# A change to a kernel

A Trainium2 kernel in Tile for eight cores. Each change is traced through the code before it is run; then its result is given, and at the end why.

## The inputs

From the reference program:

~~~python
D_MODEL = 1024
BATCH = 1
SEQ = 256
DEPTH = 2
GRID_W = 64
CTX_LEN = 256
NA_HEAD_DIM = 64
NA_WIDTH = D_MODEL // 2
NA_HEADS = NA_WIDTH // NA_HEAD_DIM
NA_KH = 8
NA_KW = 16
HG_KEY_DIM = 128
HG_WIDTH = D_MODEL // 2
HG_HEADS = HG_WIDTH // HG_KEY_DIM
HG_CHUNK = 16
EVEN_SPLITS = (NA_WIDTH, NA_WIDTH, NA_WIDTH, HG_WIDTH, HG_WIDTH, HG_WIDTH, HG_WIDTH, HG_WIDTH)
EVEN_CUTS = tuple(sum(EVEN_SPLITS[:i + 1]) for i in range(len(EVEN_SPLITS) - 1))
EVEN_IN = sum(EVEN_SPLITS)
EVEN_MIX = NA_WIDTH + HG_WIDTH
RET_QK_DIM = 256
RET_HEADS = D_MODEL // RET_QK_DIM
RET_V_DIM = 2 * RET_QK_DIM
RET_QK_W = RET_HEADS * RET_QK_DIM
RET_V_W = RET_HEADS * RET_V_DIM
RET_CHUNK = 128
ODD_CUTS = (RET_QK_W, 2 * RET_QK_W, 2 * RET_QK_W + RET_V_W)
ODD_IN = 2 * RET_QK_W + 2 * RET_V_W
FFN_DIM = 2816
N_EXPERTS = 8
TOP_K = 2
EXPERT_DIM = 3584
ROPE_BASE = 10000.0
LN_EPS = 1e-5
NORM_EPS = 1e-6
N_EVEN = (DEPTH + 1) // 2
N_ODD = DEPTH // 2
ALPHA = (2 * DEPTH) ** 0.25
def setup_float32(seed: int = 0) -> dict:
    key = jax.random.key(0)
    keys = iter(jax.random.split(key, 32))
    def nrm(shape, scale):
        return jax.random.normal(next(keys), shape, F32) * scale
    d = D_MODEL
    decay0 = jnp.log1p(-jnp.exp2(-5.0 - jnp.arange(RET_HEADS, dtype=F32)))
    return {
        'x': nrm((BATCH, SEQ, d), 1.0),
        'c': nrm((BATCH, d), 1.0),
        'ctx': nrm((BATCH, CTX_LEN, d), 1.0),
        'c_ctx': nrm((d,), 1.0),
        'ada_w': nrm((DEPTH, d, 6 * d), 0.5 * d ** -0.5),
        'ada_b': nrm((DEPTH, 6 * d), 0.02),
        'ln_g': 1.0 + nrm((DEPTH, 2, d), 0.02),
        'ln_b': nrm((DEPTH, 2, d), 0.02),
        'e_w_in': nrm((N_EVEN, d, EVEN_IN), d ** -0.5),
        'e_w_out': nrm((N_EVEN, EVEN_MIX, d), BETA * EVEN_MIX ** -0.5),
        'na_rpb': nrm((N_EVEN, NA_HEADS, 2 * NA_KH - 1, 2 * NA_KW - 1), 0.05),
        'hg_lb_logits': nrm((2, N_EVEN, HG_WIDTH), 0.5),
        'hg_norm_g': 1.0 + nrm((N_EVEN, HG_KEY_DIM), 0.02),
        'ffn_w1': nrm((N_EVEN, d, FFN_DIM), d ** -0.5),
        'ffn_w3': nrm((N_EVEN, d, FFN_DIM), d ** -0.5),
        'ffn_w2': nrm((N_EVEN, FFN_DIM, d), BETA * FFN_DIM ** -0.5),
        'o_w_in': nrm((N_ODD, d, ODD_IN), d ** -0.5),
        'o_w_out': nrm((N_ODD, RET_V_W, d), BETA * RET_V_W ** -0.5),
        'ret_log_decay': decay0 * jax.random.uniform(next(keys), (N_ODD, 2, RET_HEADS), F32, 0.9, 1.1),
        'router_w': nrm((N_ODD, d, N_EXPERTS), d ** -0.5),
        'router_b': nrm((N_ODD, N_EXPERTS), 0.01),
        'moe_w1': nrm((N_ODD, N_EXPERTS, d, EXPERT_DIM), d ** -0.5),
        'moe_w3': nrm((N_ODD, N_EXPERTS, d, EXPERT_DIM), d ** -0.5),
        'moe_w2': nrm((N_ODD, N_EXPERTS, EXPERT_DIM, d), BETA * EXPERT_DIM ** -0.5),
    }
def setup_float32(seed=0):
    import zlib
    import numpy as np
    out = dict(_drawn_inputs(seed))
    spreads = {}
    factors = {'ada_b': 4.582, 'na_rpb': 64.0, 'hg_norm_g': 60.893, 'router_b': 41.869}
    for name, (base, spread) in spreads.items():
        noise = np.random.default_rng([zlib.crc32(name.encode()), seed]).standard_normal(out[name].shape)
        drawn = base * np.exp(spread * noise) if base else spread * noise
        out[name] = jnp.asarray(drawn.astype(out[name].dtype))
    for name, factor in factors.items():
        out[name] = (out[name] * factor).astype(out[name].dtype)
    return out
def setup_inputs():
    return {k: jnp.asarray(v).astype(jnp.bfloat16) for k, v in setup_float32(0).items()}
~~~

## The kernel

This version passes the check below. Parts that the changes do not touch are left out, as marked.

~~~python
import numpy as np
import ml_dtypes
import concourse.bass as bass
from concourse import mybir
from contextlib import ExitStack
F32 = mybir.dt.float32
# ... lines 7 to 12 stand in the diff
G8 = [list(range(8))]
ALPHA = 4.0 ** 0.25
LN_EPS = 1e-5
NORM_EPS = 1e-6
DBG = None
DEPTH = 3
NOSYNC = mybir.DependencyInfo(mybir.DependencyClass.NoSync, mybir.DependencyReason.DATA)
SYNC = mybir.DependencyInfo(mybir.DependencyClass.Sync, mybir.DependencyReason.DATA)
def input_shard_spec():
    r8 = ("core_a", "core_b", "hbm")
    return {
        "ada_w": (None, None, r8),
        "na_rpb": (None, r8, None, None),
# ... lines 26 to 34 stand in the diff
    bf = ml_dtypes.bfloat16
    I = np.eye(128, dtype=np.float32)
    J = np.zeros((128, 128), np.float32)
    for b in range(2):
        J[b * 64:(b + 1) * 64, b * 64:(b + 1) * 64] = np.eye(64)[:, ::-1]
    col = np.arange(64)
    cs = np.clip(col - 8, 0, 48)
    win = (col[None, :] >= cs[:, None]) & (col[None, :] < cs[:, None] + 16)
    add = np.where(win, 0.0, -1e30)[::-1].astype(np.float32)
    R = np.zeros((128, 128), np.float32)
    for i in range(64):
        R[64 + i, i] = -1.0
        R[i, 64 + i] = 1.0
    c["ident"] = I.astype(bf)
    c["misc"] = np.concatenate([J, R, np.tile(add, (2, 1))], 1).astype(bf)
    s = np.arange(128)[:, None]
    ms = np.zeros((2, 128, 7, 4, 64), np.uint8)
    for par in range(2):
        for l in range(7):
            h = 1 << l
            t = np.array([x for x in range(128) if (x % (2 * h) >= h) == (par == 0)])[None, :]
            src = (s % (2 * h) < h) == (par == 0)
            ms[par, :, l, :, :] = ((s // (2 * h) == t // (2 * h)) & src)[:, None, :]
    c["lmask"] = ms.reshape(2, 128, 7 * 256)
    tok = np.arange(256)
    inv = 10000.0 ** (-np.arange(64, dtype=np.float64) / 64)
    cosm = np.zeros((128, 2, 256)); sinm = np.zeros((128, 2, 256))
    for k, pos in enumerate((tok // 64, tok % 64)):
        ang = pos[None, :] * np.tile(inv, 2)[:, None]
        cosm[:, k] = np.cos(ang); sinm[:, k] = np.sin(ang)
    c["rope"] = np.concatenate([cosm.reshape(128, 512), sinm.reshape(128, 512)], 1).astype(bf)
# ... lines 66 to 72 stand in the diff
    out = outs[0]
    consts = {k: nc.inline_tensor(v, name="c_" + k) for k, v in _consts().items()}
    pid = nc.partition_id()
    par = pid % 2
    head = pid // 2
    xs, cx = par * (-1) + 1, par
    slot = (xs, cx)
    sh, th = par, par * (-1) + 1
    mm = nc.tensor.matmul
    ds = bass.ds
    def dbg(name, ap):
        if DBG is not None:
            DBG(nc, name, ap)
    def bc(ap, axis, n):
        a = ap.unsqueeze(axis)
        shp_ = list(a.shape)
        shp_[axis] = n
        return a.to_broadcast(shp_)
    streams = iter(range(100))
    def exchange(dst, src, **kw):
        with tc.collective(replica_groups=G8, shared_outs=[dst], sems=1, stream=next(streams)) as cc:
            (recv,) = cc.sems
            cc.remote_dma_broadcast_einops(dst, src, remote_sem=recv, **kw)
            cc.wait_inc(recv, 16, acquire=[dst])
    top = ExitStack()
    P = top.enter_context(tc.tile_pool(name="persist", bufs=1))
    PS = top.enter_context(tc.psum_pool(name="psum", bufs=8))
    W = top.enter_context(tc.tile_pool(name="weights", bufs=1, side="right", reuse_waits="tile"))
    def ps(name, dtype=F32, cols=512):
        return PS.tile([128, cols], dtype, name=name, tag="ps")
    def warm_up(rhs, n):
        p = ps("pw")
        cols = 1
# ... lines 106 to 108 left out
        for _ in range(n):
            mm(p[:, 0:cols], lhsT=ident[0:np_, :], rhs=rhs, start=True, stop=True)
    dma = nc.sync.dma_start
    inflight = []
    gates = []
    def bulk(out, in_):
        d = dma(out=out, in_=in_)
        if len(inflight) >= DEPTH:
            tc.add_manual_dep(d.ins, inflight[-DEPTH].ins.name, SYNC, reason="bounded weight prefetch")
        if inflight:
            tc.add_manual_dep(d.ins, inflight[-1].ins.name, NOSYNC, reason="order of the loads")
        if gates:
            tc.add_manual_dep(d.ins, gates.pop().name, SYNC, reason="exchange first")
            gates.clear()
        inflight.append(d)
    def resume():
        t = P.tile([1, 4], F32, name="mark", tag="mark", bufs=2)
        i = tc.keep_in_program_order(nc.gpsimd.memset(t[:], 0.0))
        gates.append(i.ins)
# ... lines 128 to 131 left out
    A = SA.enter_context(tc.tile_pool(name="mix0", bufs=1, reuse_waits="tile"))
# ... lines 133 to 136 left out
    dma(out=vec_rows[96:104, :], in_=ins["c"].rearrange("o (k p) -> (o k) p", p=128))
    dma2(out=vec_rows[104:112, :], in_=ins["c_ctx"].rearrange("(k p) -> k p", p=128))
    ident = P.tile([128, 128], BF, name="ident")
    dma2(out=ident[:], in_=consts["ident"][:, :])
    dma2(out=vec_rows[0:96, :], in_=ins["ada_b"].rearrange("l (k p) -> (l k) p", p=128))
    DR = top.enter_context(tc.tile_pool(name="dram", bufs=1, space=bass.MemoryType.DRAM))
# ... lines 143 to 145 left out
    dma(out=rp[0:15, 48:79], in_=ins["na_rpb"][0, 0, :, :])
    adaw = [W.tile([128, 8, 768], BF, name=f"adaw{l}", offset=77824 + 12288 * l) for l in range(2)]
    def load_adaw(l):
        for hh in range(4):
            bulk(out=adaw[l][:, 2 * hh:2 * hh + 2, :], in_=ins["ada_w"][l, 256 * hh:256 * hh + 256, :].rearrange("(k p) n -> p k n", p=128))
    load_adaw(0)
    xin = A.tile([128, 2, 2, 1024], BF, name="xin")
    for v, nm in enumerate(("x", "ctx")):
        bulk(out=xin[:, v, :, :], in_=ins[nm][0, :, :].rearrange("(j p) d -> p j d", p=128))
        if v == 0:
            dma(out=scratch[:, :], in_=rp[:])
    win = W.tile([128, 8, 704], BF, name="win", offset=66560)
    ew = ins["e_w_in"]
    def ecols(off, n):
        return ew[0, :, ds(off, n)].rearrange("(k p) n -> p k n", p=128)
    bulk(out=win[:, :, 128:256], in_=ecols(par * 512 + head * 128 + 4 * 512, 128))
    bulk(out=win[:, :, 0:128], in_=ecols(head * 128 + 3 * 512, 128))
    biasR = A.tile([128, 2, 4, 64], BF, name="biasR")
    sc_ap = scratch[:, :]
    for i in range(2):
        for rr in range(2):
            r = 2 * i + rr
            dma(out=biasR[64 * rr:64 * rr + 64, i, :, :],
                 in_=bass.AP(sc_ap.tensor, sc_ap.offset + (7 - r) * 128, [[1, 64], [128, 4], [1, 64]]))
    onesc = P.tile([128, 128], BF, name="onesc")
    nc.vector.memset(onesc[:], 1.0)
    ones = P.tile([128, 128], BF, name="ones")
    nc.gpsimd.memset(ones[:], 1.0 / 1024)
    ones128 = P.tile([128, 128], BF, name="ones128")
    nc.gpsimd.memset(ones128[:], 1.0 / 128)
    ones512 = P.tile([128, 128], BF, name="ones512")
    nc.gpsimd.memset(ones512[:], 1.0 / 512)
    eps5 = P.tile([128, 1], F32, name="eps5")
    nc.vector.memset(eps5[:], LN_EPS)
    eps6 = P.tile([128, 1], F32, name="eps6")
    nc.vector.memset(eps6[:], NORM_EPS)
    def rsqrt(dst, src, eps):
        nc.scalar.activation(dst, src, ACT.Ln, bias=eps[:])
        nc.scalar.activation(dst, dst, ACT.Exp, scale=-0.5)
    ldsel = P.tile([128, 4], F32, name="ldsel")
    D = P.tile([128, 4, 128], BF, name="D")
    distq = P.tile([128, 2, 128], F32, name="distq")
    ropeq = P.tile([128, 2, 256], BF, name="ropeq")
    def own_q(ap, n):
        return ap.rearrange("p (i r s j) -> p (i r) s j", i=n, r=8, s=2)[:, :, ds(par, 1), :].rearrange("p r o j -> p r (o j)")
    def decay_tables():
        tc.keep_in_program_order(nc.gpsimd.tensor_copy(distq.rearrange("p i (r j) -> p (i r) j", j=16), own_q(dist.rearrange("p i t -> p (i t)"), 2)))
        for d in range(2):
            tc.keep_in_program_order(nc.gpsimd.tensor_copy(ldsel[:, d:d + 1], ldb[:, ds(head + 4 * d, 1)]))
        nc.gpsimd.tensor_scalar_mul(ldsel[:, 2:4], ldsel[:, 0:2], 256.0)
        nld = P.tile([128, 1], F32, name="nld")
        nc.gpsimd.tensor_scalar_mul(nld[:], ldsel[:, 1:2], -1.0)
        decs = T.tile([128, 4, 256], F32, name="decs", tag="b4", bufs=6)
# ... lines 199 to 206 left out
        nc.vector.scalar_tensor_tensor(dec[0][:], dv, 0.0, dec[0][:], ALU.is_ge, ALU.mult)
        nc.vector.scalar_tensor_tensor(dec[1][:], dv, 0.0, dec[1][:], ALU.is_le, ALU.mult)
        for a in range(2):
            nc.gpsimd.tensor_tensor(D[:, 2 * a:2 * a + 2, :].rearrange("p a q -> p (a q)"), dec[2 * a][:], dec[2 * a + 1][:], ALU.add)
        for i in range(2):
            tc.keep_in_program_order(nc.gpsimd.tensor_copy(ropeq[:, i, :].rearrange("p (r j) -> p r j", j=16), own_q(rope[:, i, :], 2)))
    vec = P.tile([128, 112], F32, name="vec")
    pv = ps("pv", BF, 1024)
    nc.tensor.transpose(pv[:, 0:112], vec_rows[0:112, :], ident[0:112, 0:112])
    sc = A.tile([128, 8, 2], BF, name="sc")
    nc.scalar.activation(sc[:], pv[:, 96:112].rearrange("p (v k) -> p k v", v=2), ACT.Silu)
# ... lines 218 to 221 left out
    def ada_start(l):
        pa = ps(f"pada{l}")
        for k in range(8):
            for i in range(6):
                mm(pa[:, 2 * i:2 * i + 2], lhsT=adaw[l][:, k, 128 * i:128 * i + 128], rhs=sc[:, k, :],
                   start=(k == 0 and i == 0), stop=(k == 7 and i == 5), skip_group_check=True)
        mine = P.tile([128, 12], F32, name=f"amine{l}")
        nc.vector.tensor_copy(mine[:], pa[:, 0:12])
        every = P.tile([128, 8, 12], F32, name=f"aevery{l}")
# ... lines 231 to 233 left out
    misc = P.tile([128, 320], BF, name="misc")
    dma(out=misc[:], in_=consts["misc"][:, :])
    jblk, rot, winadd = misc[:, 0:128], misc[:, 128:256], misc[:, 256:320]
    for s in range(3):
        bulk(out=win[:, :, 512 + 64 * s:576 + 64 * s], in_=ecols(pid * 64 + s * 512, 64))
    lmask = A.tile([128, 7, 256], U8, name="lmask")
    bulk(out=lmask[:], in_=consts["lmask"][ds(par, 1), :, :].rearrange("o p (l t) -> p (o l) t", l=7))
    bulk(out=win[:, :, 384:512], in_=ecols(head * 128 + 7 * 512, 128))
    bulk(out=win[:, :, 256:384], in_=ecols(head * 128 + 6 * 512, 128))
    xT = A.tile([128, 8, 2, 256], BF, name="xT")
    for v in range(2):
        for j in range(2):
            p1 = ps("ptr", BF, 1024)
            for dt in range(8):
                nc.tensor.transpose(p1[:, 128 * dt:128 * dt + 128], xin[:, v, j, 128 * dt:128 * dt + 128], ident[:])
            for q, cp in enumerate((nc.vector.tensor_copy, nc.scalar.copy)):
                cp(xT[:, 4 * q:4 * q + 4, ds(slot[v], 1), 128 * j:128 * j + 128].rearrange("p t o j -> p t (o j)"),
                   p1[:, 512 * q:512 * q + 512].rearrange("p (q t) -> p q t", q=4))
    xa = []
    for v in range(2):
        t = P.tile([128, 8, 32], F32, name=f"xown{v}")
        nc.gpsimd.tensor_scalar_mul(t[:], xT[:, :, ds(slot[v], 1), ds(pid * 32, 32)].rearrange("p t o j -> p t (o j)"), ALPHA)
        xa.append(t)
    ms = A.tile([128, 2, 8, 2], F32, name="ms")
    for v in range(2):
        nc.vector.tensor_tensor(ms[:, :, :, ds(slot[v], 1)].rearrange("p a t o -> p (a t o)"), e0[:, 0:16, v], vec[:, 0:16], ALU.add)
    m0 = P.tile([128, 6, 8, 2], F32, name="ada0")
    nc.gpsimd.tensor_tensor(m0.rearrange("p a b v -> p (a b) v"), e0, bc(vec[:, 0:48], 2, 2), ALU.add)
    load_adaw(1)
    dma(out=vec_rows2[0:32, :], in_=ins["ln_g"].rearrange("l k (t p) -> (l k t) p", p=128))
    dma(out=vec_rows2[32:64, :], in_=ins["ln_b"].rearrange("l k (t p) -> (l k t) p", p=128))
    dma(out=vec_rows2[64:65, :], in_=ins["hg_norm_g"][:, :])
    wout = W.tile([128, 8, 1024], BF, name="wout", offset=0)
    for hh in range(4):
        bulk(out=wout[:, 2 * hh:2 * hh + 2, :], in_=ins["e_w_out"][0, 256 * hh:256 * hh + 256, :].rearrange("(k p) n -> p k n", p=128))
    rw = P.tile([128, 8, 8], BF, name="rw")
# ... lines 270 to 277 stand in the diff
    bulk(out=rope[:], in_=consts["rope"].rearrange("p (c n) -> p c n", c=2))
    dist = P.tile([128, 2, 256], F32, name="dist")
    bulk(out=dist[:], in_=consts["dist"].rearrange("p (c n) -> p c n", c=2))
    fw1 = W.tile([128, 8, 352], BF, name="fw1", offset=16384)
    fw3 = W.tile([128, 8, 352], BF, name="fw3", offset=22016)
    bulk(out=fw1[:], in_=ins["ffn_w1"][0, :, :].rearrange("(k p) n -> p k n", p=128))
    bulk(out=fw3[:], in_=ins["ffn_w3"][0, :, :].rearrange("(k p) n -> p k n", p=128))
    spots = [102400 + 4096 * i for i in range(4)] + [77824 + 4096 * i for i in range(6)] + [66560, 70656]
    spots += [4096 * i for i in range(4)] + [16384 + 4096 * i for i in range(4)]
    spots += [33792 + 4096 * i for i in range(6)] + [58368, 62464]
    moew = []
# ... lines 289 to 302 stand in the diff
    pw = ps("pw")
    for _ in range(12):
        mm(pw[:, 0:256], lhsT=warm[:, 0:128], rhs=warm[:], start=True, stop=True)
    hn = A.tile([128, 8, 2, 256], BF, name="hn")
    for n in range(16):
        dt, s = n // 2, n % 2
        w, a, b, o = hn[:, dt, s, :], xT[:, dt, s, :], ms[:, 1, dt, s:s + 1], ms[:, 0, dt, s:s + 1]
        if n % 3 == 1:
            nc.scalar.activation(w, a, ACT.Identity, bias=o, scale=b)
        else:
            nc.vector.tensor_scalar(w, a, b, o, ALU.mult, ALU.add)
    def projT(c0, n, name):
        p = ps(name)
        for k in range(8):
            mm(p[0:n, :], lhsT=win[:, k, c0:c0 + n], rhs=hn[:, k, :, :], start=(k == 0), stop=(k == 7))
        return p
    pz = projT(128, 128, "pz")
    f = A.tile([128, 512], F32, name="f")
    ks_ = [A.tile([128, 256], BF, name=f"ks{s}") for s in range(2)]
    nc.scalar.activation(f[:], pz[:], ACT.Sigmoid)
    for s in range(2):
        nc.scalar.activation(ks_[s][:], pz[:, 256 * s:256 * s + 256], ACT.Sigmoid, scale=-1.0)
    pq = projT(0, 128, "pq")
    qq = A.tile([128, 512], BF, name="qq")
    nc.scalar.activation(qq[:], pq[:], ACT.Silu)
    pay = P.tile([128, 8, 3, 64], BF, name="pay")
    last = [None]
    def mmq(*args, **kw):
        last[0] = mm(*args, **kw)
    vv = A.tile([128, 4, 128], BF, name="vv")
    def neighbourhood():
        pqk = ps("pqk")
        for k in range(8):
# ... lines 336 to 338 left out
        for v in range(2):
            nc.scalar.activation(nq[:, 256 * v:256 * v + 256], pqk[0:64, ds(slot[v] * 256, 256)], ACT.Copy, scale=0.125)
            nc.scalar.copy(nk[:, 256 * v:256 * v + 256], pqk[64:128, ds(slot[v] * 256, 256)])
# ... lines 342 to 347 left out
        for v in range(2):
            nc.scalar.activation(pay[:, :, 1, 32 * v:32 * v + 32], pg[:, ds(slot[v] * 256, 256)].rearrange("p (s j) -> p s j", s=8), ACT.Silu)
# ... lines 350 to 352 left out
        nc.gpsimd.tensor_tensor(bias[:], biasR[:], winadd.unsqueeze(1).unsqueeze(1).to_broadcast([128, 2, 4, 64]), ALU.add)
# ... lines 354 to 358 left out
        def score(v, i):
# ... lines 360 to 366 left out
            nc.vector.tensor_reduce(mx[:, u:u + 1], s_[:, 0:nkey], axis=AX.X, op=ALU.max, negate=True)
            nc.scalar.activation(prob[:, v, i, 0:nkey], s_[:, 0:nkey], ACT.Exp, bias=mx[:, u:u + 1], accum_out=sm[:, u:u + 1])
            nc.vector.reciprocal(sm[:, u:u + 1], sm[:, u:u + 1])
# ... lines 370 to 382 left out
        for v in range(2):
            nc.scalar.copy(nv[:, 2 * v:2 * v + 2, ds(par * 64, 64)], pnv[:, ds(slot[v] * 128, 128)].rearrange("p (t n) -> p t n", t=2))
# ... lines 385 to 387 left out
        def turn(v):
            nt = 4 - 2 * v
            for t in range(nt):
                for i in range(2):
                    last[0] = nc.tensor.transpose(pt[v][:, 256 * t + 128 * i:256 * t + 128 * i + 128], prob[:, v, i, 128 * t:128 * t + 128], ident[:])
            nc.scalar.copy(probT[:, 4 - nt:4, 256 * v:256 * v + 256], pt[v][:, 0:256 * nt].rearrange("p (t n) -> p t n", t=nt))
        def mix(v):
# ... lines 395 to 397 left out
            nc.scalar.copy(pay[:, :, 2, 32 * v:32 * v + 32], pna[:, 256 * v:256 * v + 256].rearrange("p (s j) -> p s j", s=8))
# ... lines 399 to 403 left out
        nc.scalar.copy(vv[:], pvv.rearrange("p (t n) -> p t n", t=4))
# ... lines 405 to 422 left out
    for c in range(4):
        mm(p[:, 128 * c:128 * c + 128], lhsT=ks_[c // 2][:, 128 * (c % 2):128 * (c % 2) + 128], rhs=qq[:, 128 * c:128 * c + 128], start=True, stop=True)
    for s in range(2):
        nc.vector.tensor_tensor(qs_[s][:], qq[:, 256 * s:256 * s + 256], f[:, 256 * s:256 * s + 256], ALU.mult)
    nc.vector.tensor_tensor(att[:], p.rearrange("p (c t) -> p c t", c=4), bc(ident[:], 1, 4), ALU.mult)
# ... lines 428 to 430 left out
    for l in range(8):
# ... lines 432 to 437 left out
        order.enter_context(tc.issue_after(last[0].ins))
        for s in range(2):
            if l < 7:
                qv = qs_[s].rearrange("p (c b two h) -> p c b two h", c=2, two=2, h=h)
                for c in range(2):
                    mm(p[:, 128 * s + 64 * c:128 * s + 64 * c + 64], lhsT=ks_[s][:, 128 * c:128 * c + 128],
                       rhs=flat(qv[:, c, :, ds(th, 1), :]), start=True, stop=True)
            else:
                mm(p[:, 128 * s:128 * s + 128], lhsT=ks_[s][:, ds(sh * 128, 128)], rhs=qs_[s][:, ds(th * 128, 128)], start=True, stop=True)
# ... lines 447 to 478 left out
        mm(o_, lhsT=w_, rhs=a_, start=(n == 0), stop=(n == len(av_) - 1), skip_group_check=True)
    for v, cp in enumerate((nc.vector.tensor_copy, nc.scalar.copy)):
# ... lines 481 to 487 left out
    bulk(out=fw2[:, 0:2, :], in_=ins["ffn_w2"][0, 0:256, :].rearrange("(k p) n -> p k n", p=128))
    bulk(out=fw2[0:96, 2, :], in_=ins["ffn_w2"][0, 256:352, :])
# ... lines 490 to 492 left out
        bulk(out=owin[:, :, 256 * s:256 * s + 256], in_=ow[0, :, ds(off, 256)].rearrange("(k p) n -> p k n", p=128))
# ... lines 494 to 508 left out
    T = ST.enter_context(tc.tile_pool(name="tmp", bufs=1, reuse_waits="tile"))
    def fold(m, ps_, pc, l, name, nv_):
        g2 = P.tile([128, 8, nv_], F32, name=f"g2{name}")
        b2 = P.tile([128, 8, nv_], F32, name=f"b2{name}")
        s1 = m[:, pc, :, 0:nv_]
# ... lines 514 to 521 left out
    tri = P.tile([128, 128], BF, name="tri")
# ... lines 523 to 547 left out
    def layer_norm(y, gate, xo, l, g2, b2, name, on_dve=False):
# ... lines 549 to 577 left out
        for eng, t0, t1 in ((nc.gpsimd, 5, 8), (nc.vector, 0, 5)):
# ... lines 579 to 586 left out
    py = ps("py")
# ... lines 588 to 602 left out
        bulk(out=wo[:, 2 * hh:2 * hh + 2, :], in_=ins["o_w_out"][0, ds(head * 512 + 256 * hh, 256), :].rearrange("(k p) n -> p k n", p=128))
# ... lines 604 to 612 left out
    def ffn_up(v):
        last_mm = None
        aT = T.tile([128, 3, 256], BF, name=f"aT{v}", tag="aT", bufs=2)
        for mt, msz in enumerate((128, 128, 96)):
# ... lines 617 to 622 left out
            nc.vector.tensor_tensor(aT[0:msz, mt, :], sg[0:msz, :], p[0:msz, 256:512], ALU.mult)
        return aT, last_mm
    def ffn_down(v, aT):
        pay2 = T.tile([128, 8, 8, 32], BF, name=f"pay2{v}", tag="b4", bufs=6)
        for dp in range(4):
            p = ps("pf2")
            for i in range(2):
                dt = 2 * dp + i
                for k, ksz in enumerate((128, 128, 96)):
                    mm(p[:, 256 * i:256 * i + 256], lhsT=fw2[0:ksz, k, 128 * dt:128 * dt + 128], rhs=aT[0:ksz, k, :], start=(k == 0), stop=(k == 2))
            nc.vector.tensor_scalar_mul(pay2[:, :, 2 * dp, :], p[:, 0:256].rearrange("p (s j) -> p s j", s=8), m0[:, 5, 2 * dp, v:v + 1])
            nc.scalar.activation(pay2[:, :, 2 * dp + 1, :], p[:, 256:512].rearrange("p (s j) -> p s j", s=8), ACT.Copy, scale=m0[:, 5, 2 * dp + 1, v:v + 1])
        rx2 = T.tile([128, 8, 8, 32], BF, name=f"rx2{v}", tag="b4", bufs=6)
# ... lines 636 to 638 left out
    def ffn_norm(v, rx2):
        py2 = ps("py2")
        for r in range(8):
            mm(py2[:, 0:256], lhsT=ident[:], rhs=rx2[:, r, :, :], start=(r == 0), stop=(r == 7))
        zr, h2 = layer_norm(py2[:, 0:256].rearrange("p (t j) -> p t j", t=8), None, xa[v], 1, g2b[:, :, v], b2b[:, :, v], f"b{v}", on_dve=(v == 0))
        zrs.append(zr)
        h_ = T.tile([128, 8, 8, 32], BF, name=f"hall2{v}", tag="b4", bufs=6)
        exchange(h_[:], h2[:], repeat="R p t f -> S p t R f")
        hall2r.append(h_)
        hall2.append(h_.rearrange("p t r j -> p t (r j)"))
    rxs = [ffn_down(0, ffn_up(0)[0])]
    resume()
    moe_load(4)
    aT1, last_mm = ffn_up(1)
    with tc.issue_after(last_mm.ins):
        ffn_norm(0, rxs[0])
    rxs.append(ffn_down(1, aT1))
    warm_up(aT1[0:96].rearrange("p a t -> p (a t)")[:, 0:512], 8)
    resume()
    moe_load(2)
# ... lines 659 to 662 left out
    moe_load(8)
    qtok = hall2r[0].rearrange("p t r (s j) -> p t r s j", s=2)
    def qrhs(k):
        return qtok[:, k, :, ds(par, 1), :].rearrange("p r o j -> p r (o j)")
    def keys(v, name):
        p = ps(name)
        for i in range(2):
            for k in range(8):
                mm(p[:, 256 * i:256 * i + 256], lhsT=owin[:, k, 256 + 128 * i:384 + 128 * i], rhs=hall2[v][:, k, :], start=(k == 0), stop=(k == 7))
        return p
    def rotary(src, n, cs, name):
        pr = ps("prot")
        for i in range(2):
            mm(pr[:, n * i:n * i + n], lhsT=rot, rhs=src[:, i, :], start=True, stop=True)
        t1 = T.tile([128, 2 * n], F32, name=f"t1{name}", tag="f2", bufs=3)
        t2 = T.tile([128, 2 * n], F32, name=f"t2{name}", tag="f2", bufs=3)
        nc.gpsimd.tensor_tensor(t1[:], src.rearrange("p i n -> p (i n)"), cs[:, 0, :], ALU.mult)
        nc.vector.tensor_tensor(t2[:], pr[:, 0:2 * n], cs[:, 1, :], ALU.mult)
        r_ = T.tile([128, 2, n], BF, name=f"rt{name}")
        nc.vector.tensor_tensor(r_.rearrange("p i n -> p (i n)"), t1[:], t2[:], ALU.add)
        return r_
    vb = T.tile([128, 4, 512], BF, name="vb", tag="b4", bufs=6)
    def values(v):
        for j in range(2):
            p = ps("pv1")
            for k in range(8):
                mm(p[:], lhsT=hall2[v][:, k, 128 * j:128 * j + 128], rhs=owin[:, k, 512:1024], start=(k == 0), stop=(k == 7))
            nc.scalar.copy(vb[:, 2 * v + j, :], p[:])
    ab = T.tile([128, 4, 128], BF, name="ab")
    def scores(v, kt):
        p = ps("psc1")
        for j in range(2):
            for i in range(2):
                mm(p[:, 128 * j:128 * j + 128], lhsT=kt[:, i, 128 * j:128 * j + 128], rhs=qr[:, i, :], start=(i == 0), stop=(i == 1))
        nc.vector.tensor_tensor(ab[:, 2 * v:2 * v + 2, :], p[:, 0:256].rearrange("p (j n) -> p j n", j=2), D[:, 2 * v:2 * v + 2, :], ALU.mult)
# ... lines 698 to 701 left out
    for i in range(2):
        for k in range(8):
            mm(p[:, 128 * i:128 * i + 128], lhsT=owin[:, k, 128 * i:128 * i + 128], rhs=qrhs(k), start=(k == 0), stop=(k == 7))
    nc.scalar.activation(qs[:], p[:, 0:256].rearrange("p (i n) -> p i n", i=2), ACT.Copy, scale=1.0 / 16)
# ... lines 706 to 709 left out
    for i in range(4):
        for k in range(8):
            mm(p[:, 128 * i:128 * i + 128], lhsT=owin[:, k, 1024 + 128 * i:1152 + 128 * i], rhs=qrhs(k), start=(k == 0), stop=(k == 7))
    nc.scalar.activation(gq[:], p.rearrange("p (i n) -> p i n", i=4), ACT.Silu)
# ... lines 714 to 721 left out
    for s in range(4):
        for i in range(4):
            mm(po1[:, 128 * i:128 * i + 128], lhsT=vb[:, s, 128 * i:128 * i + 128], rhs=ab[:, s, :],
               start=(s == 0 and i == 0), stop=(s == 3 and i == 3), skip_group_check=True)
# ... lines 726 to 730 left out
    for w_ in range(2):
        for i in range(4):
            mm(pgn[:, 128 * w_:128 * w_ + 128], lhsT=ones512[:], rhs=o3[:, w_, i, :], start=(i == 0), stop=(i == 3))
    warm_up(o3[:, 0, :, :], 9)
    gst = T.tile([128, 3, 128], F32, name="gst")
    gn = T.tile([128, 4, 128], F32, name="gn", tag="f2", bufs=3)
    mix2 = T.tile([128, 4, 128], BF, name="mix2")
    nc.scalar.activation(gst[:, 0, :], pgn[:, 0:128], ACT.Square)
    nc.vector.tensor_tensor(gst[:, 1, :], pgn[:, 128:256], gst[:, 0, :], ALU.subtract)
    nc.vector.tensor_tensor(gn[:], o3[:, 0, :, :], bc(pgn[:, 0:128], 1, 4), ALU.subtract)
    rsqrt(gst[:, 2, :], gst[:, 1, :], eps5)
    nc.vector.tensor_tensor(gn[:], gn[:], gq[:], ALU.mult)
    for i in range(2):
        nc.vector.tensor_tensor(mix2[:, 2 * i:2 * i + 2, :], gn[:, 2 * i:2 * i + 2, :], bc(gst[:, 2, :], 1, 2), ALU.mult)
    py3 = [ps("py3") for _ in range(2)]
    for k in range(4):
        for dt in range(8):
            mm(py3[dt // 4][:, 128 * (dt % 4):128 * (dt % 4) + 128], lhsT=wo[:, k, 128 * dt:128 * dt + 128], rhs=mix2[:, k, :],
               start=(k == 0 and dt % 4 == 0), stop=(k == 3 and dt % 4 == 3), skip_group_check=True)
    pay3 = T.tile([128, 8, 8, 16], BF, name="pay3", tag="b4", bufs=6)
    p3v = [p.rearrange("p (t s j) -> p t s j", t=4, s=8) for p in py3]
    nc.vector.tensor_tensor(pay3[:, :, 0:4, :].rearrange("p s t j -> p t s j"), p3v[0],
                            m1[:, 2, 0:4, 0].unsqueeze(2).unsqueeze(3).to_broadcast([128, 4, 8, 16]), ALU.mult)
    for i in range(4):
        nc.scalar.activation(pay3[:, :, 4 + i, :], p3v[1][:, i, :, :], ACT.Copy, scale=m1[:, 2, 4 + i, 0:1])
    rx3 = T.tile([128, 8, 8, 16], BF, name="rx3", tag="b4", bufs=6)
    exchange(rx3[:], pay3[:], rearrange="R p S t f -> S p R t f")
    resume()
    moe_load(6)
    xa = [residual(zrs[0], 1, "b0")]
    dbg("x20", xa[0][:])
    ps3 = ps("ps3")
    for s in range(2):
        for h_ in range(4):
            mm(ps3[:, 128 * s:128 * s + 128], lhsT=ident[:], rhs=rx3[:, 2 * h_ + s, :, :], start=(h_ == 0), stop=(h_ == 3))
    zr3, h3 = layer_norm(ps3[:, 0:256].rearrange("p (s t j) -> p t s j", s=2, t=8), None, xa[0], 2, g2c[:, :, 0], b2c[:, :, 0], "c")
    warm_up(mix2[:], 10)
# ... lines 768 to 778 stand in the diff
        for k in range(8):
# ... lines 780 to 911 stand in the diff
            exchange(rx4[q // 2][:], dst[:], rearrange="R p S t f -> S p R t f")
    py4 = ps("py4")
    for half in range(2):
# ... lines 915 to 921 stand in the diff
            nc.tensor.transpose(pf[0:32, 128 * i:128 * i + 128], xb[:, 4 * half + i, :], ident[:])
        fin = T.tile([32, 512], BF, name=f"fin{half}")
        cp = nc.scalar.copy if half else nc.vector.tensor_copy
        cp(fin[:], pf[0:32, 0:512])
        exchange(fall[:, half, :, :], fin[:], repeat="R p f -> S p R f")
        dma(out=out[0, :, 512 * half:512 * half + 512].rearrange("(r p) d -> p r d", p=32), in_=fall[:, half, :, :])
    top.close()
~~~

## The check

Each version is built for the chip and then run in the instruction-level simulator with its race detector on. The run must end, and the outputs must be finite and agree with the reference within bounds. A version can fail by a data race, a semaphore race, a deadlock, NaN or inf, wrong values, a read of memory that it has not written, or a refusal by the build. The simulator fills memory that was never written with NaN and refuses most reads of bytes that still belong to an earlier tile. Tile gives a tile its slot at its first write; tiles of one tag take their slots in the order in which the code first writes them, while other ready work may be reordered; a deadlock over slots is found when the kernel is built.

## Change 1, to the kernel above

~~~diff
--- before.py
+++ after.py
@@ -7,6 +7,7 @@
 BF = mybir.dt.bfloat16
 U8 = mybir.dt.uint8
 I32 = mybir.dt.int32
+U32 = mybir.dt.uint32
 ACT = mybir.ActivationFunctionType
 ALU = mybir.AluOpType
 AX = mybir.AxisListType
@@ -26,9 +27,9 @@
         "ffn_w1": (None, None, r8),
         "ffn_w3": (None, None, r8),
         "ffn_w2": (None, r8, None),
-        "moe_w1": (None, r8, None, None),
-        "moe_w3": (None, r8, None, None),
-        "moe_w2": (None, r8, None, None),
+        "moe_w1": (None, None, None, r8),
+        "moe_w3": (None, None, None, r8),
+        "moe_w2": (None, None, r8, None),
     }
 def _consts():
     c = {}
@@ -66,7 +67,7 @@
     q = np.arange(256)
     d = (q[None, :] - q[:, None]).astype(np.float32)
     c["dist"] = d.reshape(2, 128, 256).transpose(1, 0, 2).reshape(128, 512).copy()
-    c["ohe"] = np.broadcast_to(np.eye(8, dtype=np.float32)[:, None, :], (8, 128, 8)).copy()
+    c["iota"] = np.arange(256, dtype=np.float32)[None, :].astype(bf)
     return c
 def kernel(tc, ins, outs):
     nc = tc.nc
@@ -270,8 +271,8 @@
     dma(out=rw[:], in_=ins["router_w"][0, :, :].rearrange("(k p) e -> p k e", p=128))
     rb_r = P.tile([128, 8], BF, name="rb_r")
     dma(out=rb_r[:], in_=bass.AP(ins["router_b"][0:1, :].tensor, 0, [[0, 128], [1, 8]]))
-    ohe = P.tile([128, 8], F32, name="ohe")
-    dma(out=ohe[:], in_=consts["ohe"][ds(pid, 1), :, :].rearrange("o p n -> p (o n)"))
+    iota = P.tile([128, 256], BF, name="iota")
+    dma(out=iota[:], in_=bass.AP(consts["iota"][0:1, :].tensor, 0, [[0, 128], [1, 256]]))
     ldb = P.tile([128, 8], BF, name="ldb")
     dma(out=ldb[:], in_=bass.AP(ins["ret_log_decay"][0, 0:1, :].tensor, 0, [[0, 128], [1, 8]]))
     rope = P.tile([128, 2, 512], BF, name="rope")
@@ -289,14 +290,16 @@
     def moe_load(n):
         for _ in range(n):
             t = len(moew)
-            c, i = t // 3, t % 3
+            e, i, hf = t // 6, t // 2 % 3, t % 2
             if i < 2:
-                a = W.tile([128, 8, 256], BF, name=f"mw{t}", offset=spots[t % len(spots)])
-                src = ins[("moe_w1", "moe_w3")[i]][0, 0, :, 256 * c:256 * c + 256]
+                a = W.tile([128, 4, 448], BF, name=f"mw{t}", offset=spots[t % len(spots)])
+                src = ins[("moe_w1", "moe_w3")[i]][0, e, 512 * hf:512 * hf + 512, :]
             else:
                 a = W.tile([128, 2, 1024], BF, name=f"mw{t}", offset=spots[t % len(spots)])
-                src = ins["moe_w2"][0, 0, 256 * c:256 * c + 256, :]
-            bulk(out=a[:], in_=src.rearrange("(k p) n -> p k n", p=128))
+                src = ins["moe_w2"][0, e, 256 * hf:256 * hf + 256 - 64 * hf, :]
+                if hf:
+                    src = bass.AP(src.tensor, src.offset, [[1024, 128], [64 * 1024, 2], [1, 1024]])
+            bulk(out=a[:], in_=src if i == 2 and hf else src.rearrange("(k p) n -> p k n", p=128))
             moew.append(a)
     warm = A.tile([128, 256], BF, name="warm")
     tc.keep_in_program_order(nc.vector.memset(warm[:], 0.0))
@@ -768,11 +771,13 @@
     hall3 = P.tile([128, 8, 8, 32], BF, name="hall3")
     exchange(hall3[:], h3[:], repeat="R p t f -> S p t R f")
     resume()
-    moe_load(18)
+    moe_load(24)
     xa = [residual(zr3, 2, "c")]
     dbg("x3", xa[0][:])
     ST.close()
     T = top.enter_context(tc.tile_pool(name="tmp2", bufs=1, reuse_waits="tile"))
+    def pair(p):
+        return p.rearrange("p (i n) -> p i n", i=2)
     h3f = hall3.rearrange("p t r j -> p t (r j)")
     plg = ps("plg")
     for j in range(2):
@@ -780,132 +785,166 @@
             mm(plg[:, 8 * j:8 * j + 8], lhsT=h3f[:, k, 128 * j:128 * j + 128], rhs=rw[:, k, :], start=(k == 0), stop=(k == 7))
     lg = T.tile([128, 2, 8], F32, name="lg")
     nc.vector.tensor_tensor(lg[:], plg[:, 0:16].rearrange("p (j e) -> p j e", j=2), bc(rb_r[:], 1, 2), ALU.add)
-    hnat = T.tile([128, 2, 1024], BF, name="hnat")
+    hnat = T.tile([128, 2, 1024], BF, name="hnat", tag="m4")
     for j in range(2):
         p = ps("phn", BF, 1024)
         for dt in range(8):
             nc.tensor.transpose(p[:, 128 * dt:128 * dt + 128], h3f[:, dt, 128 * j:128 * j + 128], ident[:])
         nc.scalar.copy(hnat[:, j, :], p[:])
     top8 = T.tile([128, 2, 8], F32, name="top8")
-    ssum = T.tile([128, 2], F32, name="ssum")
-    gate = T.tile([128, 2], F32, name="gate")
-    lown = T.tile([128, 2], F32, name="lown")
-    sel = T.tile([128, 2], F32, name="sel")
-    selb = T.tile([128, 2], BF, name="selb")
-    ltmp = T.tile([128, 2, 8], F32, name="ltmp")
+    idx8 = T.tile([128, 2, 8], U32, name="idx8")
     for j in range(2):
         nc.vector.max(top8[:, j, :], lg[:, j, :])
-    nc.vector.tensor_tensor(ltmp[:], lg[:], bc(ohe[:], 1, 2), ALU.mult)
-    nc.vector.tensor_reduce(lown[:], ltmp[:], axis=AX.X, op=ALU.add)
-    nc.vector.tensor_tensor(selb[:], lown[:], top8[:, :, 1], ALU.is_ge)
+        nc.vector.max_index(idx8[:, j, :], top8[:, j, :], lg[:, j, :])
+    hot = T.tile([128, 2, 2, 2, 8], BF, name="hot")
+    io8 = iota[:, 0:8].unsqueeze(1).unsqueeze(1).to_broadcast([128, 2, 2, 8])
+    ix2 = idx8[:, :, 0:2].unsqueeze(3).to_broadcast([128, 2, 2, 8])
+    nc.vector.tensor_tensor(hot[:, :, :, 0, :], io8, ix2, ALU.is_equal)
+    nc.vector.tensor_tensor(hot[:, :, :, 1, :], io8, ix2, ALU.is_gt)
     ppos = ps("ppos")
-    mm(ppos[:, 2:3], lhsT=onesc[:], rhs=selb[:, 0:1], start=True, stop=False)
-    mm(ppos[:, 2:3], lhsT=onesc[:], rhs=selb[:, 1:2], start=False, stop=True)
-    mm(ppos[:, 0:1], lhsT=tri[:], rhs=selb[:, 0:1], start=True, stop=True)
-    mm(ppos[:, 1:2], lhsT=tri[:], rhs=selb[:, 1:2], start=True, stop=False)
-    mm(ppos[:, 1:2], lhsT=onesc[:], rhs=selb[:, 0:1], start=False, stop=True)
-    cnt = T.tile([128, 1], I32, name="cnt")
-    nc.vector.tensor_scalar_max(cnt[:], ppos[:, 2:3], 1.0)
-    pos = T.tile([128, 2], F32, name="pos")
-    nc.vector.tensor_tensor(pos[:], ppos[:, 0:2], dist[:, 0, 0:1].to_broadcast([128, 2]), ALU.add)
-    nc.vector.tensor_tensor(sel[:], lown[:], top8[:, :, 1], ALU.is_ge)
-    G = T.tile([128, 2, 256], BF, name="G")
-    for j in range(2):
-        nc.vector.tensor_scalar(G[:, j, :], dist[:, 0, :], pos[:, j:j + 1], sel[:, j:j + 1], ALU.is_equal, ALU.mult)
-    ex2 = T.tile([128, 2, 2], F32, name="ex2")
-    nc.gpsimd.tensor_tensor(ex2[:, 0, :], top8[:, :, 1], top8[:, :, 0], ALU.subtract)
-    nc.gpsimd.tensor_tensor(ex2[:, 1, :], lown[:], top8[:, :, 0], ALU.subtract)
+    first = True
+    for r in range(2):
+        for j in range(2):
+            o = ppos[:, 8 * j:8 * j + 8]
+            mm(o, lhsT=tri[:], rhs=hot[:, j, r, 0, :], start=first, stop=False, skip_group_check=True)
+            first = False
+            if j:
+                mm(o, lhsT=onesc[:], rhs=hot[:, 0, r, 0, :], start=False, stop=False, skip_group_check=True)
+            mm(ppos[:, 16:32], lhsT=onesc[:], rhs=hot[:, j, r, :, :], start=False, stop=(r == 1 and j == 1), skip_group_check=True)
+    lps = T.tile([128, 4, 8], F32, name="lps")
+    sel = T.tile([128, 2, 8], F32, name="sel")
+    nc.vector.tensor_copy(lps[:], ppos[:, 0:32].rearrange("p (j e) -> p j e", j=4))
+    nc.vector.tensor_tensor(sel[:], hot[:, :, 0, 0, :], hot[:, :, 1, 0, :], ALU.add)
+    cnt = T.tile([128, 2, 8], I32, name="cnt")
+    nc.vector.tensor_scalar_max(cnt[:, 0, :], ppos[:, 16:24], 1.0)
+    nc.vector.tensor_copy(cnt[:, 1, :], ppos[:, 24:32])
+    G = [T.tile([128, 2, 256], BF, name=f"G{e}", tag="G", bufs=3) for e in range(8)]
+    def choose(e):
+        for j in range(2):
+            nc.vector.tensor_scalar(G[e][:, j, :], iota[:], lps[:, j, e:e + 1], sel[:, j, e:e + 1], ALU.is_equal, ALU.mult)
+    choose(0)
+    choose(1)
+    gate = T.tile([128, 2, 2], F32, name="gate")
+    ex2 = T.tile([128, 2], F32, name="ex2")
+    nc.gpsimd.tensor_tensor(ex2[:], top8[:, :, 1], top8[:, :, 0], ALU.subtract)
     nc.scalar.activation(ex2[:], ex2[:], ACT.Exp)
     act_set(SILU)
-    nc.gpsimd.tensor_scalar_add(ssum[:], ex2[:, 0, :], 1.0)
-    nc.vector.reciprocal(ssum[:], ssum[:])
-    nc.gpsimd.tensor_tensor(gate[:], ssum[:], ex2[:, 1, :], ALU.mult)
-    Gg = T.tile([128, 2, 256], BF, name="Gg")
-    GgT = T.tile([128, 2, 256], BF, name="GgT")
-    for j in range(2):
-        nc.gpsimd.tensor_scalar(Gg[:, j, :], G[:, j, :], gate[:, j:j + 1], None, ALU.mult)
-    shp = {}
-    for eng in (nc.tensor, nc.vector, nc.scalar):
-        n = eng.value_load(cnt[0:1, 0:1], min_val=1, max_val=256)
-        r1, r2 = eng.shape_register(0), eng.shape_register(1)
-        ms_ = eng.move_shape([r1, r2], [[(1, n)], [(1, n), (256, 2)]])
-        shp[eng] = (r1, r2, ms_.ins)
-    pe1, pe2, pems = shp[nc.tensor]
-    ac1, ac2, acms = shp[nc.scalar]
-    dv1, dv2, dvms = shp[nc.vector]
-    def pair(p):
-        return p.rearrange("p (i n) -> p i n", i=2)
+    nc.gpsimd.tensor_scalar_add(gate[:, :, 0], ex2[:], 1.0)
+    nc.vector.reciprocal(gate[:, :, 0], gate[:, :, 0])
+    nc.gpsimd.tensor_tensor(gate[:, :, 1], gate[:, :, 0], ex2[:], ALU.mult)
+    pm = T.tile([128, 2, 2, 8], F32, name="pm")
+    gp = T.tile([128, 2, 8], F32, name="gp")
+    place = T.tile([128, 2, 2, 2], F32, name="place")
+    nc.gpsimd.tensor_tensor(gp[:], lps[:, 0:2, :], bc(lps[:, 3, :], 1, 2), ALU.add)
+    nc.gpsimd.tensor_tensor(pm[:], hot[:, :, :, 0, :], bc(gp[:], 2, 2), ALU.mult)
+    nc.vector.tensor_reduce(place[:, 0, :, :], pm[:], axis=AX.X, op=ALU.add)
+    nc.gpsimd.tensor_scalar_add(place[:, 1, :, :], place[:, 0, :, :], -256.0)
+    Gg = T.tile([128, 2, 512], BF, name="Gg")
+    for h in range(2):
+        for j in range(2):
+            g = Gg[:, j, 256 * h:256 * h + 256]
+            gt = T.tile([128, 256], BF, name="gt", tag="gt", bufs=2)
+            g1 = gt[:]
+            nc.gpsimd.tensor_scalar(g, iota[:], place[:, h, j, 0:1], gate[:, j, 0:1], ALU.is_equal, ALU.mult)
+            nc.gpsimd.tensor_scalar(g1, iota[:], place[:, h, j, 1:2], gate[:, j, 1:2], ALU.is_equal, ALU.mult)
+            nc.gpsimd.tensor_tensor(g, g, g1, ALU.add)
+    GgT = T.tile([128, 4, 256], BF, name="GgT")
+    shp, moves = {}, []
+    for eng in (nc.tensor, nc.scalar, nc.vector):
+        shp[eng] = []
+        for e in range(8):
+            n = eng.value_load(cnt[0:1, 0, e:e + 1], min_val=1, max_val=256)
+            r = eng.shape_register(e)
+            mv = eng.move_shape([r], [[(1, n)] if eng is nc.tensor else [(1, n), (256, 2)]])
+            o = None if eng is nc.tensor else eng.value_load(cnt[0:1, 1, e:e + 1], min_val=0, max_val=512)
+            shp[eng].append((r, o))
+        moves.append(mv.ins)
     def some(ap, reg):
         return ap.shape_from_register(reg)
-    hs = T.tile([128, 8, 256], BF, name="hs")
-    aM = T.tile([128, 28, 256], BF, name="aM", tag="big")
+    hs = [T.tile([128, 8, 256], BF, name=f"hs{i}", tag=f"hs{i}") for i in range(2)]
+    aM = [T.tile([128, 4, 256], BF, name=f"aM{i}") for i in range(2)]
+    for t in aM:
+        nc.gpsimd.memset(t[0:64, 3, :], 0.0)
     s1 = [T.tile([128, 2, 256], F32, name=f"s1_{i}") for i in range(2)]
     s3 = [T.tile([128, 2, 256], F32, name=f"s3_{i}") for i in range(2)]
-    zT = T.tile([128, 8, 256], BF, name="zT")
-    for t in (*s1, *s3, zT):
+    for t in (*s1, *s3):
         nc.gpsimd.memset(t[:], 0.0)
-    with tc.issue_after(pems), tc.issue_after(acms), tc.issue_after(dvms):
+    zT = [T.tile([128, 2, 768], BF, name=f"zT{q}") for q in range(4)]
+    def gather(e):
+        r, ra, rd = (shp[g][e][0] for g in (nc.tensor, nc.scalar, nc.vector))
         for q in range(4):
             p = ps("phs")
             for i in range(2):
                 for j in range(2):
-                    mm(some(p[:, 256 * i:256 * i + 256], pe1), lhsT=hnat[:, j, 128 * (2 * q + i):128 * (2 * q + i) + 128],
-                       rhs=some(G[:, j, :], pe1), start=(j == 0), stop=(j == 1))
+                    mm(some(p[:, 256 * i:256 * i + 256], r), lhsT=hnat[:, j, 128 * (2 * q + i):128 * (2 * q + i) + 128],
+                       rhs=some(G[e][:, j, :], r), start=(j == 0), stop=(j == 1))
+            o = hs[e % 2][:, 2 * q:2 * q + 2, :]
             if q % 2:
-                nc.scalar.activation(some(hs[:, 2 * q:2 * q + 2, :], ac2), some(pair(p), ac2), ACT.Copy)
+                nc.scalar.activation(some(o, ra), some(pair(p), ra), ACT.Copy)
             else:
-                nc.vector.tensor_copy(some(hs[:, 2 * q:2 * q + 2, :], dv2), some(pair(p), dv2))
-        pd = [ps(f"pd{q}") for q in range(4)]
-        def down(c):
-            for dt in range(8):
-                for kk in range(2):
-                    mm(some(pd[dt // 2][:, 256 * (dt % 2):256 * (dt % 2) + 256], pe1), lhsT=moew[3 * c + 2][:, kk, 128 * dt:128 * dt + 128],
-                       rhs=some(aM[:, 2 * c + kk, :], pe1), start=(c == 0 and kk == 0 and dt % 2 == 0),
-                       stop=(c == 13 and kk == 1 and dt % 2 == 1), skip_group_check=True)
-        for c in range(14):
-            p1 = ps("pm1")
-            p3 = ps("pm3")
-            for p, w in ((p1, moew[3 * c]), (p3, moew[3 * c + 1])):
-                for i in range(2):
-                    for k in range(8):
-                        mm(some(p[:, 256 * i:256 * i + 256], pe1), lhsT=w[:, k, 128 * i:128 * i + 128],
-                           rhs=some(hs[:, k, :], pe1), start=(k == 0), stop=(k == 7))
-            a1 = s1[c % 2]
-            nc.scalar.activation(some(a1[:], ac2), some(pair(p1), ac2), ACT.Silu)
-            a3 = s3[c % 2]
-            nc.vector.tensor_copy(some(a3[:], dv2), some(pair(p3), dv2))
-            nc.vector.tensor_tensor(aM[:, 2 * c:2 * c + 2, :], a1[:], a3[:], ALU.mult)
-            if c:
-                down(c - 1)
+                nc.vector.tensor_copy(some(o, rd), some(pair(p), rd))
+    col = (0, 128, 256, 320)
+    def up(e, u):
+        r, ra = shp[nc.tensor][e][0], shp[nc.scalar][e][0]
+        pu = [ps("pm1"), ps("pm3")]
+        for i in range(2):
+            for x in range(2):
+                for k in range(8):
+                    mm(some(pu[i][:, 256 * x:256 * x + 256], r), lhsT=moew[6 * e + 2 * i + k // 4][:, k % 4, col[2 * u + x]:col[2 * u + x] + 128],
+                       rhs=some(hs[e % 2][:, k, :], r), start=(k == 0), stop=(k == 7))
+        nc.scalar.activation(some(s1[u][:], ra), some(pair(pu[0]), ra), ACT.Silu)
+        nc.scalar.activation(some(s3[u][:], ra), some(pair(pu[1]), ra), ACT.Copy)
+        for x in range(2):
+            p0 = 64 * (u * x)
+            nc.vector.tensor_tensor(aM[e % 2][p0:, 2 * u + x, :], s1[u][p0:, x, :], s3[u][p0:, x, :], ALU.mult)
+    def down(e):
+        r = shp[nc.tensor][e][0]
+        for q in range(4):
+            p = ps("pd")
+            for i in range(2):
+                dt = 2 * q + i
+                for k in range(4):
+                    mm(some(p[:, 256 * i:256 * i + 256], r), lhsT=moew[6 * e + 4 + k // 2][:, k % 2, 128 * dt:128 * dt + 128],
+                       rhs=some(aM[e % 2][:, k, :], r), start=(k == 0), stop=(k == 3))
+            eng, cp = (nc.scalar, nc.scalar.copy) if q else (nc.vector, nc.vector.tensor_copy)
+            cp(zT[q][:, :, ds(shp[eng][e][1], 256)], pair(p))
+    with tc.issue_after(moves[0]), tc.issue_after(moves[1]), tc.issue_after(moves[2]):
+        gather(0)
+        for e in range(8):
+            up(e, 0)
+            if e < 7:
+                gather(e + 1)
+            if e < 6:
+                choose(e + 2)
+            up(e, 1)
+            if e:
+                down(e - 1)
+            if e == 5:
+                pgt = ps("pgt", BF, 1024)
+                for b in range(4):
+                    for j in range(2):
+                        nc.tensor.transpose(pgt[:, 256 * b + 128 * j:256 * b + 128 * j + 128], Gg[:, j, 128 * b:128 * b + 128], ident[:])
+                nc.scalar.copy(GgT[:], pgt.rearrange("p (b n) -> p b n", b=4))
         act_set(LNEXP)
-        down(13)
-        for q in range(4):
-            if q % 2:
-                nc.scalar.activation(some(zT[:, 2 * q:2 * q + 2, :], ac2), some(pair(pd[q]), ac2), ACT.Copy)
-            else:
-                nc.vector.tensor_copy(some(zT[:, 2 * q:2 * q + 2, :], dv2), some(pair(pd[q]), dv2))
-    pgt = ps("pgt", BF, 1024)
-    for b in range(2):
-        for j in range(2):
-            nc.tensor.transpose(pgt[:, 256 * b + 128 * j:256 * b + 128 * j + 128], Gg[:, j, 128 * b:128 * b + 128], ident[:])
-    nc.scalar.copy(GgT[:], pgt[:, 0:512].rearrange("p (b n) -> p b n", b=2))
-    ysb = T.tile([128, 2, 1024], BF, name="ysb")
+        down(7)
+    ysb = [T.tile([128, 2, 1024], BF, name=f"ysb{i}", tag=f"hs{i}") for i in range(2)]
     rx4 = [T.tile([128, 8, 4, 32], BF, name=f"rx4{i}") for i in range(2)]
-    pay4 = [T.tile([128, 8, 4, 32], BF, name=f"pay4{i}") for i in range(2)]
+    pay4 = T.tile([128, 2, 8, 4, 32], BF, name="pay4", tag="m4")
     for q in range(4):
         p = ps("pyt", BF, 1024)
-        for b in range(2):
+        for b in range(4):
             for i in range(2):
-                nc.tensor.transpose(p[:, 256 * b + 128 * i:256 * b + 128 * i + 128], zT[:, 2 * q + i, 128 * b:128 * b + 128], ident[:])
-        cp = nc.scalar.copy if q % 2 else nc.vector.tensor_copy
-        cp(ysb[:, :, 256 * q:256 * q + 256], p[:, 0:512].rearrange("p (b n) -> p b n", b=2))
+                nc.tensor.transpose(p[:, 256 * b + 128 * i:256 * b + 128 * i + 128], zT[q][:, i, 128 * b:128 * b + 128], ident[:])
+        pv_ = p.rearrange("p (b n) -> p b n", b=4)
+        nc.vector.tensor_copy(ysb[0][:, :, 256 * q:256 * q + 256], pv_[:, 0:2, :])
+        nc.scalar.copy(ysb[1][:, :, 256 * q:256 * q + 256], pv_[:, 2:4, :])
     for q in range(4):
         p = ps("psct")
         for i in range(2):
             dt = 2 * q + i
-            for b in range(2):
-                mm(p[:, 256 * i:256 * i + 256], lhsT=ysb[:, b, 128 * dt:128 * dt + 128], rhs=GgT[:, b, :], start=(b == 0), stop=(b == 1))
-        dst = pay4[q // 2]
+            for b in range(4):
+                mm(p[:, 256 * i:256 * i + 256], lhsT=ysb[b // 2][:, b % 2, 128 * dt:128 * dt + 128], rhs=GgT[:, b, :], start=(b == 0), stop=(b == 3))
+        dst = pay4[:, q // 2, :, :, :]
         nc.vector.tensor_scalar_mul(dst[:, :, 2 * (q % 2), :], p[:, 0:256].rearrange("p (s j) -> p s j", s=8), m1[:, 5, 2 * q, 0:1])
         nc.scalar.activation(dst[:, :, 2 * (q % 2) + 1, :], p[:, 256:512].rearrange("p (s j) -> p s j", s=8), ACT.Copy, scale=m1[:, 5, 2 * q + 1, 0:1])
         if q % 2:
@@ -915,7 +954,7 @@
         for r in range(8):
             mm(py4[:, 128 * half:128 * half + 128], lhsT=ident[:], rhs=rx4[half][:, r, :, :], start=(r == 0), stop=(r == 7))
     _, xb = layer_norm(py4[:, 0:256].rearrange("p (t j) -> p t j", t=8), None, xa[0], 3, lng[:, 3, :], lnb[:, 3, :], "d")
-    fall = T.tile([32, 2, 8, 512], BF, name="fall", tag="big")
+    fall = W.tile([32, 2, 8, 512], BF, name="fall", offset=0)
     for half in range(2):
         pf = ps("pfin", BF, 1024)
         for i in range(4):
~~~

### Trace

1. Hunks in order.
 - U32 dtype is added.
 - The MoE weights are sharded over the hidden width, 3584/8 = 448 per core, instead of one expert per core.
 - `ohe` becomes `iota`, 0..255 in bf16.
 - `moe_load` makes six tiles per expert, 48 in all. The final load goes from 18 to 24.
 - `hnat` takes tag `m4`, shared with `pay4`.
 - Routing is rewritten: `idx8`, `hot`, `ppos`, `lps`, `cnt`, `place`, `Gg`.
 - There are eight shape registers per engine, plus offset registers on scalar and vector.
 - `hs`/`ysb` share tags `hs0`/`hs1`; `G` has 3 buffers; `aM` is two tiles; `zT` is four tiles 768 wide.
 - The loop is now gather/up/down per expert. `down` copies with a dynamic offset.
 - The combine runs over four slot blocks, and `fall` moves to `W` at offset 0.

2. Does `moe_load` make every tile that is read? The highest index is `6 * 7 + 4 + 1` = 47, so 48 tiles are needed. Printed calls give 4+2+8+6+24 = 44. The old printed calls gave 38 against a need of 14·3 = 42, so the left-out lines account for 4. That gives 48, which agrees.

3. Spots: 4+6+2+4+4+6+2 = 28. A `[128,4,448]` tile is 3584 B and a `[128,2,1024]` tile 4096 B, so both fit the 4096 B pitch. Tile 28 (e=4) reuses tile 0 (e=0, read by `up(0)`). Tile 47 reuses spot 19 (tile 19, e=3, read by `up(3)`). Loads wait for experts at least four earlier, so no cycle arises. `fall` is 2·8·512·2 = 16384 B at offset 0, over spots 12..15. Their last tenants are 40..43, read by `down(6)` and `up(7)`, both ahead of `fall`. That closes.

4. Is the 448-wide slice covered once? `col = (0, 128, 256, 320)`: the fourth block is columns 320..447, and 320..383 repeat the third. `p0 = 64 * (u * x)` writes only partitions 64..127 of `aM[...][:, 3, :]`, and `nc.gpsimd.memset(t[0:64, 3, :], 0.0)` zeroes the rest. For `moe_w2` with hf=1, rows start at 256; the pattern `[64 * 1024, 2]` gives rows 256+p and 320+p, the last being 447. Repeated rows meet zeros. Both inputs of the product start at partition 64, one quadrant, which meets the Trainium skill's VectorE rule on two SBUF inputs.

5. Routing values. `hot[..., 0, :]` marks the chosen expert; `hot[..., 1, :]` is `iota > idx`, so its total at e counts assignments to experts below e, which is the start offset. `ppos` uses one bank: the first matmul has `start=first`, later ones have start=False. On the Trainium skill's PSUM page, a clear bit means overwrite and a set bit means add, so columns 8:16 and 16:32 start clean. The old code compared `t - p` with `tri` sum minus p, so `tri` gives the rank directly, and `iota == lps` is the same test. Counts reach 512 at most, exact in fp32.

6. Gates: `gate0 = 1/(1+ex)` and `gate1 = gate0*ex`. `place` is rank plus offset, 0..511; half h=1 subtracts 256. `Gg` therefore has two nonzero entries per token. `pgt` transposes four blocks into 1024 bf16 columns, one full bank. These shapes agree.

7. Slots. `G` with 3 buffers: `choose(3)` at e=1 needs `G[0]`, released by `gather(0)`. `choose(7)` at e=5 needs `G[4]`, released by `gather(4)` at e=3. `ysb[0]` waits for `hs[0]`, last read by `up(6,1)`; `ysb[1]` for `hs[1]`, last read by `up(7,1)`. `pay4` waits for `hnat`, last read by `gather(7)`. No cycle.

8. Do partial-width SBUF values get read whole? `hs` is written over n columns and read through `some(hs..., r)` with the same n. `s1` and `s3` are read over 256 columns by the product, and both are memset beforehand, so the tails are zero or an earlier expert's values in the same tile. `down` reads `aM` through `some`. Each is closed.

9. PSUM in `down`. The matmuls write `some(p[:, 256 * i:256 * i + 256], r)`, only n columns of each half. The drain is `cp(zT[q][:, :, ds(shp[eng][e][1], 256)], pair(p))`: `pair(p)` carries no shape register, so 256 columns of each half are read. For a mean expert n = 512/8 = 64, so columns 64..255 and 320..511 of the bank are read without this `pd` tile having written them.

10. Does anything fill those columns? `p = ps("pd")` is a fresh tile of tag `ps`, eight rotating banks, with no memset. `start=True` clears bits over the bank, not data, as the Trainium skill says of `first_mm`. The columns therefore hold what the bank's earlier tenant left, such as `phn` (1024 bf16 columns, a full bank), `phs` or `pm1`. The removed code drained through `some(pair(pd[q]), ...)`, stopping at n; that bound is gone here.

11. Would the result survive? At e=0 the copy covers slots 0..255, and e=1 overwrites from its own offset. The last expert ends at 512, and only slots 0..511 are transposed. Garbage beyond n is always overwritten or falls in 512..767. The offset is at most 512, so the end is at most 768, in bounds. Each `zT[q]` is written by one engine throughout, vector for q=0 and scalar otherwise; its copies overlap in one tile, write after write, so Tile keeps the overwrite order the code's. Values would be right on a machine that tolerates the read; the check refuses a read of bytes that still belong to an earlier tile. All experts would need n = 256 to avoid it, but their counts sum to 512, so some expert must read short. The read occurs on every schedule.

12. Remaining places. `issue_after(moves...)` names only the e=7 move of each engine. Whether moves 0..6 stay ahead of it rests on the builder's treatment of register instructions, which printed lines do not show. Space: `zT` 12288, `hs` 8192, four `s` tiles 8192, `aM` 4096, `G` 3072, `Gg` and `GgT` 4096 replace a 14 KiB `aM`/16 KiB `fall` slot and separate `ysb`, `pay4`. The total is about even.

13. Weighing: routing, sharding, slots and offsets agree by hand. The unbounded `pair(p)` read in `down` is met at the first drain with n below 256, on every schedule, and ranks above the possible move order. The forecast is a refused read of PSUM bytes left by an earlier tile. The doubt is whether the simulator counts a shape-register write as covering its whole static pattern.

Verdict before the run: it reads memory that it has not written, or goes out of bounds (chance of passing: 36 in 100).

### Result

The version read memory that it had not written, or went out of bounds.

~~~text
concourse.bass_interp.WorkerFailure: Worker process crashed during simulation: 1 (exit code 1), 2 (exit code 1), 3 (exit code 1), 4 (exit code 1), 5 (exit code 1), 6 (exit code 1), 7 (exit code 1), 8 (exit code 1)
Worker 1 raised RuntimeError: Attempt to read data for psum tensor pd_2574 (id: 104) accessed memory that's potentially conflicting with
- po1_1496 (line 103, id: 72)
(The other workers' errors are in this exception's `raised`, and on stderr.)
~~~

## Trying a fix

Steps 9 to 11 found it: `pd_2574` (id 104) is a `pd` tile of `down`, and the columns beyond n still belong to `po1_1496` (id 72). The repair must give those columns an owner; zeroing `p` first keeps the matmuls short and leaves `zT`'s 768-column row step alone.

~~~diff
--- before.py
+++ after.py
@@ -902,4 +902,5 @@
         for q in range(4):
             p = ps("pd")
+            nc.vector.memset(p[:], 0.0)
             for i in range(2):
                 dt = 2 * q + i
~~~

Each `pd` bank is written whole before its matmuls. `start=True` clears bits, not data, so the tail stays zero and `pair(p)` reads only bytes of this tile. The tail in `zT` is overwritten by the next expert or lies past slot 511. The new risk is a slot taken by a vector write in the `ps` rotation, but older tiles drain without it. A hidden fault in routing or combine weighs more. Chance of passing: 77 in 100.

The patched version passed the check.

The run confirms the cure in the simulator alone, since the patched version was not run on a chip: each drain now reads only bytes that its own tile holds. The patch adds 32 whole-bank memsets, each ordered before its matmuls. It only quiets the check: the tails that it sets to zero reach no output, as step 11 shows. That "must give those columns an owner" is too strong: a drain bounded by the shape register into an SBUF tile with a 256-column row step would also stop the read.

## Why change 1 failed

The check refuses a read of bytes that still belong to an earlier tile, and a matmul through a shape register writes only the register's n columns, not its static pattern. The `start=True` of such a matmul does not help, since it clears bits and no data. Before the change, `some(pair(pd[q]), dv2)` and its scalar twin ended the read at n.

On a chip the values would likely come out right: bytes past n are overwritten by the next expert's copy or land in slots from 512 on, which no transpose reads. The chip's PSUM has no tile ownership, and the matmul precedes the copy, so only the checker objects. Not run on a chip.

The trace in hindsight. The forecast was right, and steps 9 to 11 decided it. Step 13's doubt, "whether the simulator counts a shape-register write as covering its whole static pattern", is settled by the first run: it does not. The byte counts in step 12's space estimate hold, but its list of what is replaced is incomplete: the old `hs`, `zT`, `G`, `Gg`, `GgT` and four `s` tiles took 19456 B as well. Step 2 inferred 4 from left-out calls. Step 12's order of moves 0..6 stays unshown; the patched version keeps `issue_after(moves...)` and passes.

To carry over. When matmuls write PSUM through a shape register, check that the copy that drains the bank carries the same bound or that the rest of the bank was written first through the same tile, above all when a change turns the drain into a fixed-width copy at a dynamic offset.
